# A change to a kernel

A Trainium2 kernel in raw Bass. Each change is traced through the code before it is run; then its result is given, and at the end why.

## The inputs

From the reference program:

~~~python
D_MODEL = 1024
BATCH = 1
SEQ = 512
DEPTH = 1
DEC_BATCH = 8
DEC_SEQ = 8
PAST_LEN = 1024
PAGE_SIZE = 128
C_CONV = 512
CONV_K = 31
N_HEADS = 8
N_KV = 2
HEAD_DIM = 64
HPG = N_HEADS // N_KV
CMP_BLOCK = 32
CMP_STRIDE = 16
CMP_RATIO = CMP_BLOCK // CMP_STRIDE
SEL_BLOCK = 64
N_SEL = 16
WINDOW = 512
Q_BLOCK = 128
ROPE_THETA = 10000.0
FORCE_BONUS = 1000.0
NEG_INF = -1e30
N_GROUPS = 4
EXP_PER_GROUP = 8
N_EXPERTS = N_GROUPS * EXP_PER_GROUP
TOP_K_IN_GROUP = 2
D_EXPERT = 128
EPS = 1e-6
KV_W = N_KV * HEAD_DIM
IN_SPLITS = (2 * C_CONV, N_HEADS * HEAD_DIM, KV_W, KV_W, KV_W, KV_W, KV_W, KV_W, 3 * N_HEADS, 2 * D_MODEL)
IN_COLS = sum(IN_SPLITS)
kernel_name = 'hybrid_conformer_nsa_hmoe_step'
~~~

The reference program's inputs, by name, type and shape:

~~~text
x_prompt: float32 [1, 512, 1024]
x_sample: float32 [8, 8, 1024]
cache_k_cmp: float32 [1, 80, 128, 2, 64]
cache_v_cmp: float32 [1, 80, 128, 2, 64]
cache_k_sel: float32 [1, 80, 128, 2, 64]
cache_v_sel: float32 [1, 80, 128, 2, 64]
state_k_win: float32 [1, 8, 512, 2, 64]
state_v_win: float32 [1, 8, 512, 2, 64]
state_conv: float32 [1, 8, 30, 512]
page_table: int32 [8, 8]
g_mix: float32 [1, 1024]
w_in: float32 [1, 1024, 4376]
w_dw: float32 [1, 31, 512]
b_dw: float32 [1, 512]
conv_norm_g: float32 [1, 512]
conv_norm_b: float32 [1, 512]
w_conv_out: float32 [1, 512, 1024]
w_ck1: float32 [1, 32, 64, 64]
b_ck1: float32 [1, 64]
w_ck2: float32 [1, 64, 64]
w_cv1: float32 [1, 32, 64, 64]
b_cv1: float32 [1, 64]
w_cv2: float32 [1, 64, 64]
w_nsa_out: float32 [1, 512, 1024]
w_o: float32 [1, 1024, 1024]
g_ffn: float32 [1, 1024]
w_rg: float32 [1, 1024, 4]
b_rg: float32 [1, 4]
w_re: float32 [1, 1024, 32]
b_re: float32 [1, 32]
w_gate: float32 [1, 32, 1024, 128]
w_up: float32 [1, 32, 1024, 128]
w_down: float32 [1, 32, 128, 1024]
g_final: float32 [1024]
~~~

## The kernel

This version passes the check below. Parts that the changes do not touch are left out, as marked.

~~~python
from contextlib import ExitStack
import numpy as np
import concourse.bass as bass
from concourse import mybir
F32 = mybir.dt.float32
BF16 = mybir.dt.bfloat16
I32 = mybir.dt.int32
U16 = mybir.dt.uint16
ALU = mybir.AluOpType
ACT = mybir.ActivationFunctionType
AX = mybir.AxisListType
P = 128
D = 1024
KD = D // P
SEQ, DB, DS = 512, 8, 8
NS_TOK = DB * DS
T = SEQ + NS_TOK
NT = (T + P - 1) // P
TS = [min(P, T - P * i) for i in range(NT)]
QT = SEQ // P
C = 512
CC = C // P
TAPS = 31
PAD = TAPS - 1
HD = 64
# ... lines 26 to 33 left out
WB = WIN // P
# ... lines 35 to 46 left out
EPS = 1e-6
NEG = -1e30
U0, Q0, KV0, NG0, MG0, NCOL = 0, 1024, 1536, 2304, 2328, 4376
KVN = MG0 - KV0
# ... lines 51 to 57 stand in the diff
          ("raw", 1, 2), ("raw", 1, 3), ("q", 2), ("raw", 1, 4), ("raw", 1, 5), ("rope", 1), ("raw", 1, 6), ("raw", 1, 7), ("own", 1), ("rope", 2),
          ("w1", 1), ("w1own", 1), ("q", 3), ("w2", 1), "w2own", ("rope", 3)]
J_ATT = len(ORDER)
ORDER += [("keys", 0, 0), ("keys", 0, 1)] + mg_jobs(0, 4) + ["mean"] + mg_jobs(4, 8) + [("keys", 0, 2)] + mg_jobs(8, 10) + ["var"] + mg_jobs(10, 24)
ORDER += [("small", 0), ("mg", 24), ("pcn", 0), ("mg", 25), ("imp", 0), ("mg", 26), ("head", 0), ("mg", 27)]
for p in range(DB // 2):
    more = p + 1 < DB // 2
    ORDER += [("sel", p)] + [("turn", p - 1)] * (p > 0) + [("keys", p + 1, n) for n in (2, 0, 1)] * more + [("small", p + 1)] * more + [("mg", 28 + p)]
    ORDER += [("pt", p), ("pt2", p)] + [("pcn", p + 1)] * more + [("out", p)] + [("imp", p + 1), ("head", p + 1)] * more
ORDER += [("turn", DB // 2 - 1)]
assert len(set(ORDER)) == len(ORDER)
JOB = {name: n for n, name in enumerate(ORDER)}
HOMES = {"sel": 0, "pt": 0, "small": 1, "pt2": 1, "imp": 1, "pcn": 2, "head": 2, "out": 3, "turn": 3}
PLACE, USED = [], [0] * SLOTS
for n, name in enumerate(ORDER):
# ... lines 73 to 77 left out
LATER = [USED[s] - len(range(s, len(ORDER), SLOTS)) for s in range(SLOTS)]
def home_of(j):
    return PLACE[j] if j < len(ORDER) else (j % SLOTS, j // SLOTS + LATER[j % SLOTS])
J_OUT = len(ORDER)
# ... lines 82 to 96 left out
def build(nc, a):
    o = a["outs"]
    with ExitStack() as ctx:
        def sem(name):
            return ctx.enter_context(nc.semaphore(name))
# ... lines 102 to 104 left out
        def slot(j):
            return ps[:, home_of(j)[0], :]
# ... lines 107 to 118 left out
        def claim(pe, j, it=None, per=0, after=()):
            wants = [want(x, it, per, 1) for x in after]
            if home_of(j)[1]:
                wants.append(want(j, it, per, 0))
            highest(pe, emptied, wants)
        def take(eng, *jobs, it=None, per=0):
            highest(eng, filled, [want(j, it, per, 1) for j in jobs])
        def result_of(eng, *jobs, it=None, per=0):
            highest(eng, emptied, [want(j, it, per, 1) for j in jobs])
        def fill(ins, j):
            ins.then_inc(filled[home_of(j)[0]], 1)
        def give(ins, j):
            ins.then_inc(emptied[home_of(j)[0]], 1)
# ... lines 132 to 135 left out
            def do(self, ins):
                self.n += 1
                ins.then_inc(self.s, 1)
                self.sync()
# ... lines 140 to 152 left out
        h = sb("h", [P, NT, D])
        xT = sb("xT", [P, KD, T])
        mgT = sb("mgT", [P, 2 * KD, T])
        keep1 = sb("keep1", [P, NT * KVN + NT * 2 * P])
# ... lines 157 to 162 left out
        ident = sb("ident", [P, P])
# ... lines 164 to 172 left out
        gmix = sb("gmix", [P, KD])
# ... lines 174 to 182 left out
        pmod = sb("pmod", [P, 4])
        ss = sb("ss", [P, 3, 8])
        rs = sb("rs", [P, 3, 8])
        mhalf = sb("mhalf", [P, 8])
# ... lines 187 to 212 left out
        wdw = cut(4000, CC, TAPS, base=k3)
# ... lines 214 to 216 left out
        kv = cut(0, NT, KVN, base=k1)
        rot = cut(NT * KVN, NT, 2, P, base=k1)
# ... lines 219 to 221 left out
        xs = cut(0, NT, D)
        wkv = cut(0, KD, KVN, base=mg_flat)
# ... lines 224 to 227 left out
        anew = cut(11648, CC, NS_TOK)
        wdr = cut(11904, C, parts=TAPS)
        cst = cut(12416, 2, C)
# ... lines 231 to 244 left out
        Pc = [cut(3584 + 256 * s, QT * NKV, STR_P) for s in range(2)]
# ... lines 246 to 269 left out
        wco = cut(0, CC, D, base=k1)
        wno = [cut(1024 * c, D, base=k2) for c in range(3)] + [cut(12700, D)]
        gfin = cut(3072, D, base=k2)
        mt = cut(11072, 2, T)
        wo = cut(0, KD, D)
        xs2 = cut(0, NT, D, base=k1)
# ... lines 276 to 287 left out
        ye = [cut(1024 * s, D, base=cv_flat) for s in range(2)]
        sil = [cut(2048 + P * s, P, base=cv_flat) for s in range(2)]
        xe = [cut(1024 * s, D, base=k2) for s in range(3)] + [cut(0, D, base=oT_flat)]
        hid = [cut(13312 + P * s, P) for s in range(2)]
        hidT = [cut(13568 + P * s, P) for s in range(2)]
        got = [cut(0, NT, D, base=k1), cut(0, NT, D)]
# ... lines 294 to 300 left out
        xT_flat = xT[:, :, :].rearrange("p a b -> p (a b)")
# ... lines 302 to 304 left out
        WU = D
        gu_homes = [(k3, 0), (k3, 2), (None, 10), (None, 0), (None, 2), (None, 5), (xT_flat, 0), (k1, 0), (k1, 2)]
        dn_homes = [(None, 8), (None, 9), (None, 12), (oT_flat, 1), (None, 4), (None, 7), (xT_flat, 2), (xT_flat, 3), (k1, 4)]
        HOMES_W = len(gu_homes)
        wgu = [cut(WU * n, 2, KD, P, base=b) for b, n in gu_homes]
        wdn = [cut(WU * n, D, base=b) for b, n in dn_homes]
# ... lines 311 to 317 stand in the diff
        s_xs = sem("s_xs")
        s_dve = sem("s_dve")
        s_act = sem("s_act")
# ... lines 321 to 409 left out
        w_in_v = a["w_in"][0].rearrange("(k p) n -> p k n", p=P)
# ... lines 411 to 433 left out
        idx_loads = [(pidx[n * 64:(n + 1) * 64, r:r + 1], pt[2 * r + n, :].unsqueeze(1).to_broadcast([NPG, 8]).unsqueeze(2)) for n in range(2) for r in range(DB // 2)]
        quad_pt = pt.rearrange("b (h p) -> p (b h)", h=2)
        idx_loads += [(pidx[n * 32:(n + 1) * 32, DB // 2:], quad_pt[n:n + 1, :].to_broadcast([32, 2 * DB])) for n in range(4)]
        ALL_CONST = 16 * len(consts)
        firsts = [(ident[:, :], a["c_ident"]), (mhalf[:, :], a["c_mhalf"]), (gmix[:, :], a["g_mix"].rearrange("l (k p) -> p (l k)", p=P))]
# ... lines 439 to 464 left out
        cbank, obank = ps[:, 3, 0:512], ps[:, 3, 512:1024]
        cscores = cbank[:, 0:QT * NKV * STR_P].rearrange("p (n k) -> p n k", k=STR_P)
        cstat = [stats[:, 16 * NU + 24 * c:16 * NU + 24 * c + 24].rearrange("p (s n) -> p s n", s=3) for c in range(HPG)]
# ... lines 468 to 477 stand in the diff
                col = U0 + (1 - n % 2) * C + n // 2 * P
                sp.dma_start(wring[n % 4], w_in_v[:, :, col:col + P]).then_inc(s_wring[n % 4], 16)
            def compress_weights(name):
                for r in range(2):
                    sp.dma_start(w1[:, :, r * HD:(r + 1) * HD],
# ... lines 483 to 489 stand in the diff
                glu_weights(n)
            wqv = a["w_in"][0, :, Q0:Q0 + C].rearrange("(k p) (g c e) -> p k g c e", p=P, g=NKV, c=HPG)
            for c in range(HPG):
# ... lines 493 to 497 left out
            def mg_weights(n):
                if n >= 3:
                    take(sp, JOB["mg", 2 * n - 5])
                sp.dma_start(wmg[n % 3], w_in_v[:, :, MG0 + n * P:MG0 + (n + 1) * P]).then_inc(s_wmg[n % 3], 16)
# ... lines 502 to 542 left out
            for i in range(QT):
                sp.dma_start(h[:, i, :], a["x_prompt"][0, i * P:(i + 1) * P, :]).then_inc(s_x, 16)
            sp.dma_start(h[0:NS_TOK, QT, :], a["x_sample"].rearrange("b t d -> (b t) d")).then_inc(s_x, 16)
# ... lines 546 to 552 left out
            def down(x, e=None):
                sp.dma_start(wdn[x % HOMES_W].unsqueeze(1), a["w_down"][0, expert_of(x) if e is None else e].rearrange("e f n -> f e n")).then_inc(s_wd[x % HOMES_W], 16)
            take(sp, J_OUT - 1)
            sp.dma_start(wo, a["w_o"][0].rearrange("(k p) n -> p k n", p=P)).then_inc(s_wo, 16)
            sp.dma_start(gfin, a["g_final"].rearrange("(o n) -> o n", o=1).to_broadcast([P, D])).then_inc(s_gfin, 16)
# ... lines 558 to 564 left out
            sp.dma_start(brow[:, 0:NG], a["b_rg"].to_broadcast([P, NG])).then_inc(s_wr, 16)
            sp.dma_start(brow[:, NG:NR], a["b_re"].to_broadcast([P, NE])).then_inc(s_wr, 16)
            sp.dma_start(tri, a["c_tri"]).then_inc(s_wr, 16)
            sp.dma_start(cidx, a["c_idx"].to_broadcast([P, N_CIDX])).then_inc(s_wr, 16)
# ... lines 569 to 571 left out
            def rows_kept(i):
                sp.wait_ge(s_xs, NT + i + 1)
                sp.dma_start(a["xscratch"][i * P:i * P + TS[i], :], xs2[0:TS[i], i, :]).then_inc(s_scat, 16)
            for i in range(QT):
# ... lines 576 to 581 left out
            for i in range(QT, NT):
# ... lines 583 to 644 left out
            for i in range(NT):
                for n in range(2):
                    sp.dma_start(got[n][0:TS[i], i, :], a["yscratch"][n * T + i * P:n * T + i * P + TS[i], :]).then_inc(s_got[i], 16)
            for i in range(NT):
                sp.wait_ge(s_final, i + 1)
                if i < QT:
                    sp.dma_start(o["y_prompt"][0, i * P:(i + 1) * P, :], h[:, i, :]).then_inc(s_out, 16)
                else:
                    sp.dma_start(o["y_sample"].rearrange("b t d -> (b t) d"), h[0:NS_TOK, i, :]).then_inc(s_out, 16)
# ... lines 654 to 657 left out
            sp.wait_ge(s_moved, 16 * 3)
        def on(t, i):
            return slice(0, TS[i])
        def halves(x):
# ... lines 662 to 671 stand in the diff
                c = slice(i, i + 1)
                st.do(nc.gpsimd.tensor_scalar(rs[:, n, c], ss[:, n, c], 1.0 / D, EPS, ALU.mult, ALU.add))
                nc.gpsimd.tensor_tensor(rs[:, n, c], rs[:, n, c], mhalf[:, c], ALU.pow).then_inc(s_pow, 1)
        def spread(copy, how, j, u):
# ... lines 676 to 688 left out
        def _(pool):
            st = Steps(pool, s_pool)
            nc.gpsimd.memset(ss[:, :, :], 1.0).then_inc(s_pads, 1)
            nc.gpsimd.memset(aP[:, :, 0:PAD], 0.0).then_inc(s_pads, 1)
            nc.gpsimd.memset(pre, 0.0).then_inc(s_pads, 1)
# ... lines 694 to 701 stand in the diff
            for name, st_name in (("k_win_s", "state_k_win"), ("v_win_s", "state_v_win")):
# ... lines 703 to 708 stand in the diff
                x = kv[r, i, 2 * P:6 * P].rearrange("p (s x) -> p s x", x=2 * P)[:, :, 0:P].rearrange("p s (g h e) -> p s g h e", g=NKV, h=2)
                y = rot[r, i, :, :].rearrange("p s (g h e) -> p s g h e", g=NKV, h=2)
                full = [TS[i], 2, NKV, 32]
                for g in range(NKV):
                    co = cosR[r, i, :].unsqueeze(1).to_broadcast([TS[i], 2, 32])
                    si = sinR[r, i, :].unsqueeze(1).to_broadcast([TS[i], 2, 32])
# ... lines 715 to 720 left out
                    ins = nc.gpsimd.tensor_tensor(y[:, :, g, 1, :], t0, t1, ALU.add)
# ... lines 722 to 726 left out
                rope(i)
            pool.wait_ge(s_idx, 16 * len(idx_loads))
            nc.gpsimd.tensor_scalar(gidx[:, 0:DB // 2], pidx[:, 0:DB // 2], float(PAGE // 16), pmod[:, 0:1], ALU.mult, ALU.add)
            st.do(nc.gpsimd.tensor_scalar(gidx[:, DB // 2:], pidx[:, DB // 2:], float(PAGE // 4), pmod[:, 1:2], ALU.mult, ALU.add))
# ... lines 731 to 737 stand in the diff
                rope(i)
            def new_inputs(c):
                result_of(pool, JOB["ga", c])
                nc.gpsimd.tensor_copy(aS[:, c, :, PAD:], anew[:, c, :].rearrange("p (b t) -> p b t", t=DS)).then_inc(s_anew, 1)
            pool.wait_ge(s_rope, NT)
            pool.dma_start(tok(o["k_sel_p"]), rot[:, 0:QT, 0, :]).then_inc(s_kvout, 16)
            pool.dma_start(tok(o["v_sel_p"]), kv[:, 0:QT, 3 * P:4 * P]).then_inc(s_kvout, 16)
            pool.dma_start(tok(o["k_win_p"]), rot[:, 0:QT, 1, :]).then_inc(s_kvout, 16)
            pool.dma_start(tok(o["v_win_p"]), kv[:, 0:QT, 5 * P:6 * P]).then_inc(s_kvout, 16)
            S64 = slice(0, NS_TOK)
            for name, src in (("k_cmp_s", kv[S64, QT, 0:P]), ("v_cmp_s", kv[S64, QT, P:2 * P]),
                              ("k_sel_s", rot[S64, QT, 0, :]), ("v_sel_s", kv[S64, QT, 3 * P:4 * P])):
                pool.dma_start(rows(o[name]), src).then_inc(s_kvout, 16)
            for b in range(DB):
                rb = slice(b * DS, (b + 1) * DS)
                pool.dma_start(o["k_win_s"][0, b, WIN - DS:WIN].rearrange("t g d -> t (g d)"), rot[rb, QT, 1, :]).then_inc(s_kvout, 16)
                pool.dma_start(o["v_win_s"][0, b, WIN - DS:WIN].rearrange("t g d -> t (g d)"), kv[rb, QT, 5 * P:6 * P]).then_inc(s_kvout, 16)
# ... lines 755 to 761 left out
            pool.dma_start(a["gscratch"], gates[S64, QT, :]).then_inc(s_gsw, 16)
            pool.wait_ge(s_gsw, 16)
            for b in range(DB):
                src = a["gscratch"][b * DS:(b + 1) * DS, :].rearrange("t (h r) -> h t r", r=3)
                pool.dma_start(gS[(b % 2) * 64:(b % 2) * 64 + 64, b // 2, :], src).then_inc(s_gs, 16)
# ... lines 767 to 778 left out
            result_of(pool, JOB["cso"])
# ... lines 780 to 797 left out
            def queries_of(pair):
                y, z = qbd[pair % 2], kdyn[pair % 2]
                for s in range(2):
                    for g in range(NKV):
                        src = qs[:, s, :, pair * 2 * DS:(pair + 1) * 2 * DS].rearrange("p c (b t) -> p b c t", b=2)
                        dst = y[:, s, :, g * HPG * DS:(g + 1) * HPG * DS].rearrange("p b (c t) -> p b c t", t=DS)
                        nc.gpsimd.tensor_scalar(dst, src, pmod[:, 2 + g:3 + g], None, ALU.mult).then_inc(s_qbd, 1)
# ... lines 805 to 833 left out
            scales_by_tile(pool, st, 1)
# ... lines 835 to 840 left out
            def rows_out(p):
                result_of(pool, J_MOE + 4 * p + 2, J_MOE + 4 * p + 3)
# ... lines 843 to 859 left out
            scales_by_tile(pool, st, 2)
        @block.scalar
        def _(act):
# ... lines 863 to 876 stand in the diff
            for i in range(NT):
                j = JOB["kv", i]
                take(act, j)
                if i < QT:
                    give(nc.scalar.activation(kv[:, i, :], slot(j)[:, 0:KVN], ACT.Copy), j)
                else:
                    half = KVN // 2
                    nc.scalar.activation(kv[0:NS_TOK, i, 0:half], slot(j)[0:NS_TOK, 0:half], ACT.Copy)
                    give(nc.scalar.activation(kv[0:NS_TOK, i, half:], slot(j)[NS_TOK:P, 512:512 + half], ACT.Copy), j)
                if i == QT - 1:
                    result_of(act, j)
                    act.dma_start(tok(o["k_cmp_p"]), kv[:, 0:QT, 0:P]).then_inc(s_kcout, 16)
                    act.dma_start(tok(o["v_cmp_p"]), kv[:, 0:QT, P:2 * P]).then_inc(s_kcout, 16)
            result_of(act, JOB["kv", QT])
            for i in range(NT):
                nc.scalar.activation(gates[on(kv, i), i, :], kv[on(kv, i), i, 6 * P:KVN], ACT.Sigmoid).then_inc(s_gates, 1)
            def gate_sigmoid(c):
                j = JOB["gs", c]
                take(act, j)
                if c >= 2:
                    result_of(act, JOB["ga", c - 2])
                give(nc.scalar.activation(halves(sg[c % 2]), tokens(j), ACT.Sigmoid), j)
            def spread_raw(n, *us):
                for u in us:
                    j = JOB["raw", n, u]
                    take(act, j)
                    give(spread(nc.scalar.activation, (ACT.Copy,), j, u), j)
            def spread_raw_own(n):
                j = JOB["own", n]
                take(act, j)
                give(spread_own(nc.scalar.activation, (ACT.Copy,), j), j)
            def upper_halves(n):
                j = JOB["w1", n]
                take(act, j)
                nc.scalar.activation(upper[:, :, 0:STR_S], slot(j)[HD:P, :].rearrange("p (g n) -> p g n", g=NKV), ACT.Copy).then_inc(s_upper, 1)
                j = JOB["w1own", n]
                take(act, j)
                nc.scalar.activation(upper[:, :, STR_S:STR], slot(j)[HD:P, 0:2 * STR_P].rearrange("p (g n) -> p g n", g=NKV), ACT.Copy).then_inc(s_upper, 1)
            def compress_silu(n):
                result_of(act, JOB["w1", n], JOB["w1own", n])
                nc.scalar.activation(upper, pre, ACT.Silu).then_inc(s_silu, 1)
            def queries(c):
                j = JOB["q", c]
                take(act, j)
                nc.scalar.activation(halves(qT[:, c, :]), tokens(j), ACT.Copy, scale=HD ** -0.5)
                give(nc.scalar.activation(qs[:, 0, c, :], tokens(j)[:, 1, T // 2 - NS_TOK:], ACT.Copy, scale=HD ** -0.5), j)
# ... lines 923 to 932 left out
            nc.scalar.activation(cso[0:PAD, 0, :], slot(j)[0:PAD, 0:C], ACT.Copy)
            give(nc.scalar.activation(cso[0:NS_TOK, 1, :], slot(j)[0:NS_TOK, C:2 * C], ACT.Copy), j)
# ... lines 935 to 948 left out
            give(nc.scalar.activation(vcS[:, :, :].rearrange("p b n -> p (b n)"), slot(j)[0:HD, :], ACT.Copy), j)
            def merge_gate(n, src):
                half = T // 2
                return nc.scalar.activation(mgT[:, n // 2, (n % 2) * half:(n % 2 + 1) * half], src[:, 0:half], ACT.Sigmoid)
# ... lines 953 to 971 left out
            def cmp_turned(c):
# ... lines 973 to 975 left out
                nc.scalar.activation(PcT, cbank[0:2 * STR_P, :], ACT.Copy).then_inc(s_cpt, 1)
            def probs_turned(u):
# ... lines 978 to 981 left out
                nc.scalar.activation(x.prob_t[:, 1, 0:x.width], turned[1][:, 0:x.width], ACT.Copy).then_inc(s_pt[1], 1)
            def heads_out(c):
                act.wait_ge(s_pv, (c + 1) * PER_C)
                nc.scalar.activation(oT[:, c, 0:SEQ], obank, ACT.Copy).then_inc(s_oT, 1)
# ... lines 986 to 1013 left out
            def cmp_turned(pair):
                j = JOB["pcn", pair]
                take(act, j)
                give(nc.scalar.activation(pcT[0:NCS, :], slot(j)[0:NCS, 0:P], ACT.Copy), j)
# ... lines 1018 to 1021 left out
            give(nc.scalar.activation(halves(rstd), tokens(j), ACT.Copy), j)
# ... lines 1023 to 1032 left out
            give(nc.scalar.activation(halves(rstd), tokens(j), ACT.Copy), j)
# ... lines 1034 to 1037 left out
            for c in range(CC):
                act.wait_ge(s_cn, c + 1)
                nc.scalar.activation(cv[:, c, :], cv[:, c, :], ACT.Silu, scale=cng[:, c:c + 1], bias=cnb[:, c:c + 1]).then_inc(s_silc, 1)
# ... lines 1041 to 1045 left out
            def sample_pair(pair):
# ... lines 1047 to 1061 left out
                nc.scalar.activation(PTs[:, 8:12, :].rearrange("p a b -> p (a b)"), slot(j)[:, 0:512], ACT.Copy)
                nc.scalar.activation(PTn[0:DS, 0:2, :].rearrange("p a b -> p (a b)"), slot(j)[0:DS, 512:768], ACT.Copy)
                give(nc.scalar.activation(PTn[0:NCS, 2, :], slot(j)[0:NCS, 768:896], ACT.Copy), j)
# ... lines 1065 to 1068 left out
            for i in range(NT):
                result_of(act, JOB["wo", i])
                nc.scalar.activation(xs2[on(h, i), i, :], h[on(h, i), i, :], ACT.Square, accum_out=ss[on(h, i), 1, i:i + 1]).then_inc(s_sq, 1)
# ... lines 1072 to 1075 left out
            def activate(p):
                j = J_MOE + 4 * p
                take(act, j + 1)
                if p >= 2:
                    result_of(act, j - 7)
                nc.scalar.activation(sil[p % 2], slot(j + 1)[:, 0:F], ACT.Silu).then_inc(s_sil, 1)
            def results(p):
# ... lines 1083 to 1085 left out
                for half in range(2):
                    take(act, j + 2 + half)
                    give(nc.scalar.activation(ye[p % 2][:, half * 512:(half + 1) * 512], slot(j + 2 + half)[:, 0:512], ACT.Copy), j + 2 + half)
# ... lines 1089 to 1099 left out
            for i in range(NT):
                act.wait_ge(s_hy, i + 1)
                nc.scalar.activation(got[0][on(h, i), i, :], h[on(h, i), i, :], ACT.Square, accum_out=ss[on(h, i), 2, i:i + 1]).then_inc(s_sq, 1)
        @block.vector
# ... lines 1104 to 1117 stand in the diff
                result_of(dve, JOB["gs", c])
                half = T // 2
                V.tensor_tensor(aP[:, c, PAD:PAD + half], tokens(j)[:, 0, :], sg[c % 2][:, 0:half], ALU.mult)
                V.tensor_tensor(aP[:, c, PAD + half:], tokens(j)[:, 1, 0:SEQ - half], sg[c % 2][:, half:SEQ], ALU.mult)
# ... lines 1122 to 1126 left out
            def tap(c, k):
                if k == 0:
                    result_of(dve, JOB["ga", c])
                    V.tensor_scalar(cv[:, c, 0:SEQ], aP[:, c, 0:SEQ], wdw[:, c, 0:1], bdw[:, c:c + 1], ALU.mult, ALU.add).then_inc(s_tap[c], 1)
                else:
                    dve.wait_ge(s_tap[c], k)
                    V.scalar_tensor_tensor(cv[:, c, 0:SEQ], aP[:, c, k:k + SEQ], wdw[:, c, k:k + 1], cv[:, c, 0:SEQ], ALU.mult, ALU.add).then_inc(s_tap[c], 1)
# ... lines 1134 to 1144 left out
            def conv_sample(t0, t1):
                if t0 == 0:
                    dve.wait_ge(s_anew, CC)
                    result_of(dve, JOB["ga", CC - 2], JOB["ga", CC - 1])
                weights = wdw[:, :, :].unsqueeze(2).to_broadcast([P, CC, DB, TAPS])
# ... lines 1150 to 1160 left out
            def compress_pre(n):
# ... lines 1162 to 1165 left out
                for g in range(NKV):
                    lo = slot(j)[0:HD, g * 512:(g + 1) * 512].rearrange("p (b n) -> p b n", b=DB)
                    last = V.scalar_tensor_tensor(pre[:, g, 0:STR_S].rearrange("p (b n) -> p b n", b=DB)[:, :, 0:NCS], lo[:, :, 0:NCS], b1[:, n:n + 1],
# ... lines 1169 to 1177 left out
            def rotated(c):
                j = JOB["rope", c]
                result_of(dve, JOB["q", c])
# ... lines 1181 to 1183 left out
                result_of(dve, j)
                V.tensor_tensor(qrot[:, c, :], qtmp[:, 0, 0:SEQ], qtmp[:, 1, 0:SEQ], ALU.add).then_inc(s_qrot, 1)
                st.do(V.tensor_tensor(qs[:, 1, c, :], qtmp[:, 0, SEQ:T], qtmp[:, 1, SEQ:T], ALU.add))
            j = JOB["cst"]
# ... lines 1188 to 1192 left out
            j = JOB["wdw"]
            take(dve, j)
            give(V.tensor_copy(wdw[:, :, :].rearrange("p c k -> p (c k)"), slot(j)[:, 0:CC * TAPS]), j)
            dve.wait_ge(s_const, ALL_CONST)
# ... lines 1197 to 1200 left out
            result_of(dve, JOB["cst"], JOB["wdw"])
# ... lines 1202 to 1310 left out
            def drop_least(pair):
# ... lines 1312 to 1314 left out
                result_of(dve, j)
# ... lines 1316 to 1320 left out
            def selected_maxima(pair):
                j, x, v = JOB["sel", pair], imp[pair % 2], sv[pair % 2]
                take(dve, j)
                for hf in range(2):
                    sl = slot(j)[:, hf * 512:(hf + 1) * 512].rearrange("p (r b n) -> p r b n", r=4, n=16)
                    dropped = x[:, 4, hf * 8:(hf + 1) * 8].unsqueeze(1).unsqueeze(3).to_broadcast([P, 4, 8, 16])
                    ins = V.tensor_tensor(sl, sl, dropped, ALU.add)
# ... lines 1328 to 1331 left out
            def scaled(pair):
# ... lines 1333 to 1339 left out
                for lo, hi, c in ((0, PAST, 1), (PAST, PAST + WIN, 2), (CMP0 - 2 * DS, CMP0 - DS, 1), (CMP0 - DS, CMP0, 2), (CMP0, PW, 0)):
                    V.tensor_scalar(x[:, lo:hi], x[:, lo:hi], v[:, 32 + c:33 + c], None, ALU.mult).then_inc(s_scaled, 1)
            def turned_out(pair):
# ... lines 1343 to 1345 left out
                for g in range(NKV):
                    r = slice(g * HD, (g + 1) * HD)
                    src = slot(j)[r, 0:P].rearrange("p (b x) -> p b x", b=2)[:, :, g * 32:(g + 1) * 32].rearrange("p b (c t) -> p b c t", t=DS)
                    last = V.tensor_copy(oT[r, :, at:at + 2 * DS].rearrange("p c (b t) -> p b c t", t=DS), src)
# ... lines 1350 to 1352 left out
            result_of(dve, j)
            for c in range(CC):
                V.tensor_tensor(cv[:, c, :], cv[:, c, :], rstd, ALU.subtract).then_inc(s_xc, 1)
            result_of(dve, JOB["var"])
            V.tensor_scalar(rstd, rstd, EPS, None, ALU.add).then_inc(s_eps, 1)
# ... lines 1358 to 1394 left out
            for m in range(KD):
# ... lines 1396 to 1400 left out
                take(dve, j + 1)
                give(V.tensor_tensor(halves(mt[:, 1, :]), tokens(j + 1), halves(mgT[:, KD + m, :]), ALU.mult), j + 1)
                result_of(dve, j)
# ... lines 1404 to 1413 stand in the diff
                if i < QT:
                    give(V.tensor_tensor(h[:, i, :], h[:, i, :], slot(j), ALU.add), j)
                else:
                    V.tensor_tensor(h[0:NS_TOK, i, 0:512], h[0:NS_TOK, i, 0:512], slot(j)[0:NS_TOK, 0:512], ALU.add)
                    give(V.tensor_tensor(h[0:NS_TOK, i, 512:], h[0:NS_TOK, i, 512:], slot(j)[NS_TOK:P, 512:], ALU.add), j)
            def normed_turned(i):
                j, n = JOB["n2", i], TS[i]
                take(dve, j)
                g = gffn[:, :].unsqueeze(2).to_broadcast([P, KD, n])
                give(V.tensor_tensor(xT[:, :, i * P:i * P + n], slot(j).rearrange("p (k c) -> p k c", c=P)[:, :, 0:n], g, ALU.mult), j)
# ... lines 1424 to 1456 left out
            result_of(dve, JOB["lg", NT - 1])
            lgG, lgE = lg[:, :, 0:NG], lg[:, :, NG:NR].rearrange("p t (g e) -> p t g e", g=NG)
            v3 = lambda n, w: rt[:, n, 0:NT * w].rearrange("p (t w) -> p t w", w=w)
            wide = lambda x, w: x.to_broadcast([P, NT, w])
            def first_best(best, eq, x, w, idx, out):
                st.do(V.tensor_reduce(best[:, :, 0], x, AX.X, ALU.max))
                st.do(V.tensor_tensor(eq, x, wide(best, w), ALU.is_equal))
                ib = idx.unsqueeze(1).to_broadcast([P, NT, w])
# ... lines 1465 to 1471 left out
            st.do(V.tensor_tensor(pick, lgE, gsel.unsqueeze(3).to_broadcast([P, NT, NG, EPG]), ALU.mult))
# ... lines 1473 to 1486 left out
            for oh, out in ((oh1, first), (oh2, second)):
                st.do(V.tensor_tensor(by_e(out), gsel.unsqueeze(3).to_broadcast([P, NT, NG, EPG]),
                                      oh.unsqueeze(2).to_broadcast([P, NT, NG, EPG]), ALU.mult))
# ... lines 1490 to 1494 left out
            result_of(dve, J_POS)
# ... lines 1496 to 1504 left out
            st.do(V.tensor_tensor(over, total.unsqueeze(2).to_broadcast([P, NE, MAX_OVER]), limits.unsqueeze(1).to_broadcast([P, NE, MAX_OVER]), ALU.is_gt))
# ... lines 1506 to 1508 left out
            src = 0
            for step in (1, 2, 4, 8, 16):
                st.do(V.tensor_tensor(run[1 - src][:, 16:16 + NE], run[src][:, 16:16 + NE], run[src][:, 16 - step:16 - step + NE], ALU.add))
                src = 1 - src
            ends = run[src][:, 16:16 + NE]
# ... lines 1514 to 1521 left out
            st.do(V.tensor_tensor(prod.rearrange("p (c x) -> p c x", c=2), both.rearrange("p (c x) -> p c x", c=2),
                                  before.unsqueeze(1).to_broadcast([P, 2, NT * NE]), ALU.mult))
            st.do(V.tensor_reduce(at, prod_t, AX.X, ALU.add))
            for out, by_expert in ((row, e_row), (jump, shift)):
                st.do(V.tensor_tensor(prod_t, both.rearrange("p (t e) -> p t e", e=NE), by_expert.unsqueeze(1).to_broadcast([P, 2 * NT, NE]), ALU.mult))
# ... lines 1527 to 1531 left out
            wide_at = lambda x, w: x.unsqueeze(2).to_broadcast([P, 2 * NT, w])
            st.do(V.memset(passed[:, :, NBLK:], 0.0))
            st.do(V.tensor_tensor(passed[:, :, 0:NBLK], wide_at(slot_at, NBLK), edges.unsqueeze(1).to_broadcast([P, 2 * NT, NBLK]), ALU.is_ge))
            st.do(V.tensor_reduce(block_no, passed[:, :, 0:NBLK], AX.X, ALU.add))
            st.do(V.scalar_tensor_tensor(block_no, block_no, -float(BR), slot_at, ALU.mult, ALU.add))
            V.tensor_tensor(in_row, rows64.unsqueeze(1).to_broadcast([P, 2 * NT, BR]), wide_at(block_no, BR), ALU.is_equal).then_inc(s_onehot, 1)
# ... lines 1538 to 1540 left out
            st.do(V.tensor_tensor(owner, ends.unsqueeze(1).to_broadcast([P, N_OVER, NE]), blocks.unsqueeze(2).to_broadcast([P, N_OVER, NE]), ALU.is_le))
# ... lines 1542 to 1547 left out
            result_of(dve, J_INV)
# ... lines 1549 to 1554 left out
            def put_rows(p):
                j = J_MOE + 4 * p
                take(dve, *([j, j - 7] if p >= 2 else [j]))
                g = gffn2[:, :].unsqueeze(2).to_broadcast([P, KD, P])
# ... lines 1559 to 1577 left out
            experts(0, NUSUAL)
            dve.wait_ge(s_eid, 2)
            more = more_blocks(dve)
            with dve.If(more < NE):
# ... lines 1582 to 1588 stand in the diff
                r = on(h, i)
                dve.wait_ge(s_got[i], 32)
                st.do(V.scalar_tensor_tensor(h[r, i, :], got[0][r, i, :], rt[r, 15, i:i + 1], h[r, i, :], ALU.mult, ALU.add))
                V.scalar_tensor_tensor(h[r, i, :], got[1][r, i, :], rt[r, 16, i:i + 1], h[r, i, :], ALU.mult, ALU.add).then_inc(s_hy, 1)
                if i:
                    final(i - 1)
            final(NT - 1)
        @block.tensor
# ... lines 1597 to 1609 stand in the diff
                    for k in range(n_k):
# ... lines 1611 to 1627 stand in the diff
                    for k in range(KD):
                        for b in range(2):
# ... lines 1630 to 1635 stand in the diff
            for c in range(CC):
                for half in range(2):
                    at = (c // 2) * 512 + (c % 2) * 240 + half * 120
                    last = tr(slot(j)[:, at:at + 120], cst[0:120, half, c * P:(c + 1) * P], ident[0:120, 0:120])
            fill(last, j)
            j = JOB["wdw"]
            claim(pe, j)
            for c in range(CC):
                last = tr(slot(j)[:, c * TAPS:(c + 1) * TAPS], wdr[:, c * P:(c + 1) * P], ident[0:TAPS, 0:TAPS])
            fill(last, j)
            def glu(name, c):
                n = 2 * c + ("gs", "ga").index(name)
                pe.wait_ge(s_wring[n % 4], 16 * (n // 4 + 1))
                project(JOB[name, c], lambda k: wring[n % 4][:, k, :], xT, KD)
            def keys_turned(s):
                j = JOB["kt", s]
                claim(pe, j)
                pe.wait_ge(s_rope, NT)
                for i in range(NT):
                    last = tr(slot(j)[:, i * P:i * P + TS[i]], rot[on(h, i), i, s, :], ident[on(h, i), on(h, i)])
                fill(last, j)
            def raw_turned(n, *us):
                for u in us:
# ... lines 1659 to 1662 left out
                    claim(pe, j)
                    for k in range(KD):
                        last = tr(slot(j)[:, k * P:(k + 1) * P], raw[r % 2][:, (u % 2) * KD + k, :], ident[:, :])
                    fill(last, j)
            def own_turned(n):
                j = JOB["own", n]
                src = (raw[0], raw_own)[n]
                pe.wait_ge(*((s_raw[0], 48) if n == 0 else (s_own, 16)))
                claim(pe, j)
                for k in range(16):
                    last = tr(slot(j)[:, k * STR_P:(k + 1) * STR_P], src[0:STR_P, k, :], ident[0:STR_P, 0:STR_P])
                fill(last, j)
            def compress_first(n):
                j = JOB["w1", n]
                pe.wait_ge(s_w1, 32 * (n + 1))
                result_of(pe, *[JOB["raw", n, u] for u in range(4, DB)], JOB["own", n])
                claim(pe, j)
# ... lines 1680 to 1682 left out
                fill(last, j)
                j = JOB["w1own", n]
                claim(pe, j)
# ... lines 1686 to 1688 left out
                fill(last, j)
            def queries(c):
                pe.wait_ge(s_wq[c], 32)
                project(JOB["q", c], lambda k: wq[c][:, k, :], xT, KD)
            def rotated(c):
                j = JOB["rope", c]
                result_of(pe, JOB["q", c])
                claim(pe, j)
                for b in range(2):
                    last = mm(tokens(j)[:, b, :], perm[:, :], halves(qT[:, c, :])[:, b, :], start=True, stop=True)
                fill(last, j)
# ... lines 1700 to 1717 left out
            claim(pe, j)
            for c in range(CC):
                result_of(pe, JOB["ga", c])
            for c in range(CC):
                tr(slot(j)[0:PAD, c * P:(c + 1) * P], aP[:, c, SEQ:SEQ + PAD], ident[:, :])
                last = tr(slot(j)[0:NS_TOK, C + c * P:C + (c + 1) * P], anew[:, c, :], ident[:, :])
            fill(last, j)
            own_turned(0)
            pe.wait_ge(s_const, ALL_CONST)
# ... lines 1727 to 1732 left out
            claim(pe, j)
# ... lines 1734 to 1850 left out
            def keys(pair, *ns):
                for n in ns:
# ... lines 1853 to 1855 left out
                    for p in range(NPG):
                        src = kraw[n][:, p, :] if n < 2 else kwraw[:, p // WB, p % WB, :]
# ... lines 1858 to 1999 left out
            def normed_turned(i):
                j, n = JOB["n2", i], TS[i]
                pe.wait_ge(s_xs, NT + i + 1)
# ... lines 2003 to 2056 left out
            def hidden(p):
                pe.wait_ge(s_hid, p + 1)
                tr(slot(J_MOE + 4 * p + 1)[:, 512:512 + P], hid[p % 2], ident[:, :]).then_inc(s_hidT, 1)
# ... lines 2060 to 2138 left out
def kernel(**inputs):
# ... lines 2140 to 2148 left out
    args["gscratch"] = nc.dram_tensor("gscratch", (NS_TOK, 3 * NH), F32).ap()
# ... lines 2150 to 2153 left out
~~~

## The check

Each version is built for the chip and then run in the instruction-level simulator with its race detector on. The run must end, and the outputs must be finite and agree with the reference within bounds. A version can fail by a data race, a semaphore race, a deadlock, NaN or inf, wrong values, a read of memory that it has not written, or a refusal by the build. The simulator fills memory that was never written with NaN and refuses most reads of bytes that still belong to an earlier tile.

## Change 1, to the kernel above

~~~diff
--- before.py
+++ after.py
@@ -51,7 +51,7 @@
 SLOTS = 4
 def mg_jobs(n0, n1):
     return [("mg", n) for n in range(n0, n1)]
-ORDER = [("norm", k) for k in range(KD)] + [("kv", i) for i in range(NT)] + ["cst", "wdw"]
+ORDER = [("norm", 0), ("norm", 1), ("kv", 0), ("norm", 2), ("norm", 3), ("kv", 1), ("norm", 4), ("kv", 2), ("kv", 3), ("kv", 4), "cst", "wdw"]
 ORDER += [("gs", 0), ("ga", 0), ("raw", 0, 0), ("kt", 0), ("gs", 1), ("raw", 0, 1), ("ga", 1), ("raw", 0, 2), ("kt", 1),
           ("gs", 2), ("raw", 0, 3), ("ga", 2), ("raw", 0, 4), ("gs", 3), ("raw", 0, 5), ("ga", 3), ("raw", 0, 6), ("raw", 0, 7), "cso"]
 ORDER += [("own", 0), ("q", 0), ("w1", 0), ("w1own", 0), ("raw", 1, 0), ("raw", 1, 1), ("q", 1), ("w2", 0), ("rope", 0),
@@ -311,7 +311,8 @@
         s_first = sem("s_first")
         s_const = sem("s_const")
         s_x = sem("s_x")
-        s_wkv = sem("s_wkv")
+        s_x_tile = [sem(f"s_x_tile{i}") for i in range(NT)]
+        s_wkv = [sem(f"s_wkv{n}") for n in range(KD // 2)]
         s_wring = [sem(f"s_wring{s}") for s in range(4)]
         s_sq = sem("s_sq")
         s_pow = sem("s_pow")
@@ -468,10 +469,9 @@
         @block.sync
         def _(sp):
             for i in range(QT):
-                sp.dma_start(h[:, i, :], a["x_prompt"][0, i * P:(i + 1) * P, :]).then_inc(s_x, 16)
-            sp.dma_start(h[0:NS_TOK, QT, :], a["x_sample"].rearrange("b t d -> (b t) d")).then_inc(s_x, 16)
-            sp.wait_ge(s_x, 16 * NT)
-            sp.dma_start(wkv, w_in_v[:, :, KV0:KV0 + KVN]).then_inc(s_wkv, 16)
+                sp.dma_start(h[:, i, :], a["x_prompt"][0, i * P:(i + 1) * P, :]).then_inc(s_x_tile[i], 16)
+                sp.dma_start(wkv[:, 2 * i:2 * i + 2, :], w_in_v[:, 2 * i:2 * i + 2, KV0:KV0 + KVN]).then_inc(s_wkv[i], 16)
+            sp.dma_start(h[0:NS_TOK, QT, :], a["x_sample"].rearrange("b t d -> (b t) d")).then_inc(s_x_tile[QT], 16)
             sp.dma_start(wdr, a["w_dw"][0]).then_inc(s_cst, 16)
             sp.dma_start(cst[0:120, :, :], a["state_conv"][0].rearrange("(a b) k c -> (b k) a c", a=2)).then_inc(s_cst, 16)
             def glu_weights(n):
@@ -483,7 +483,7 @@
                                  a[name][0, r * 16:(r + 1) * 16].rearrange("(j q) d e -> (q d) j e", q=2)).then_inc(s_w1, 16)
             for n in range(4):
                 glu_weights(n)
-            take(sp, JOB["norm", KD - 1])
+            take(sp, JOB["norm", NT - 1])
             compress_weights("w_ck1")
             for n in range(4, 2 * CC):
                 take(sp, JOB[("gs", "ga")[n % 2], n // 2 - 2])
@@ -662,10 +662,6 @@
             return x.rearrange("p (b n) -> p b n", b=2)
         def tokens(j):
             return halves(slot(j))[:, :, 0:T // 2]
-        def scales(pool, st, n):
-            pool.wait_ge(s_sq, NT * (n + 1))
-            st.do(nc.gpsimd.tensor_scalar(rs[:, n, 0:NT], ss[:, n, 0:NT], 1.0 / D, EPS, ALU.mult, ALU.add))
-            nc.gpsimd.tensor_tensor(rs[:, n, 0:NT], rs[:, n, 0:NT], mhalf[:, 0:NT], ALU.pow).then_inc(s_pow, 1)
         def scales_by_tile(pool, st, n):
             for i in range(NT):
                 pool.wait_ge(s_sq, NT * n + i + 1)
@@ -694,8 +690,9 @@
             nc.gpsimd.memset(kcB[:, :], 0.0).then_inc(s_pads, 1)
             nc.gpsimd.memset(vcB[:, :], 0.0).then_inc(s_pads, 1)
             pool.wait_ge(s_first, 16 * len(firsts))
-            scales(pool, st, 0)
-            pool.wait_ge(s_const, ALL_CONST)
+            scales_by_tile(pool, st, 0)
+            for n in range(KD // 2):
+                pool.wait_ge(s_wkv[n], 16)
             for dst, src in idx_loads:
                 with nc.allow_non_contiguous_dma(reason="a few words"):
                     pool.dma_start(dst, src).then_inc(s_idx, 16)
@@ -703,6 +700,7 @@
                 pool.dma_start(o[name][0, :, 0:WIN - DS].rearrange("b r g d -> b (r g d)"),
                                a[st_name][0, :, DS:WIN].rearrange("b r g d -> b (r g d)")).then_inc(s_moved, 16)
             pool.dma_start(o["conv_s"][0, :, 0:PAD - DS, :], a["state_conv"][0, :, DS:PAD, :]).then_inc(s_moved, 16)
+            pool.wait_ge(s_const, ALL_CONST)
             def rope(i):
                 result_of(pool, JOB["kv", i])
                 r = on(h, i)
@@ -731,7 +729,7 @@
             def strides(n, r):
                 pool.indirect_dma_start(raw[r % 2].rearrange("p a b -> p (a b)"), None, strides_of[("cache_k_cmp", "cache_v_cmp")[n]],
                                         bass.IndirectOffsetOnAxis(ap=gidx[:, r:r + 1], axis=0)).then_inc(s_raw[r % 2], 16)
-            take(pool, JOB["norm", KD - 1])
+            take(pool, JOB["norm", NT - 1])
             strides(0, 0)
             strides(0, 1)
             for i in range(2, NT):
@@ -863,14 +861,10 @@
             for dst, src in firsts:
                 with nc.allow_non_contiguous_dma(reason="small vectors, once"):
                     act.dma_start(dst, src).then_inc(s_first, 16)
-            act.wait_ge(s_x, 16 * NT)
             act.wait_ge(s_pads, 1)
             for i in range(NT):
+                act.wait_ge(s_x_tile[i], 16)
                 nc.scalar.activation(xs[on(xs, i), i, :], h[on(h, i), i, :], ACT.Square, accum_out=ss[on(ss, i), 0, i:i + 1]).then_inc(s_sq, 1)
-            for k in range(1, KD, 2):
-                j = JOB["norm", k]
-                take(act, j)
-                give(nc.scalar.activation(xT[:, k, :], slot(j)[:, 0:T], ACT.Copy, scale=gmix[:, k:k + 1]), j)
             for dst, src in consts:
                 with nc.allow_non_contiguous_dma(reason="small vectors, once"):
                     act.dma_start(dst, src).then_inc(s_const, 16)
@@ -1104,14 +1098,24 @@
         def _(dve):
             st = Steps(dve, s_dve)
             V = nc.vector
-            dve.wait_ge(s_pow, 1)
-            for i in range(NT):
+            def row_scaled(i):
+                dve.wait_ge(s_pow, i + 1)
                 r = on(h, i)
                 V.tensor_scalar(xs[r, i, :], h[r, i, :], rs[r, 0, i:i + 1], None, ALU.mult).then_inc(s_xs, 1)
-            for k in range(0, KD, 2):
-                j = JOB["norm", k]
+            def row_turned(i):
+                j, n = JOB["norm", i], TS[i]
                 take(dve, j)
-                give(V.tensor_scalar(xT[:, k, :], slot(j)[:, 0:T], gmix[:, k:k + 1], None, ALU.mult), j)
+                g = gmix[:, :].unsqueeze(2).to_broadcast([P, KD, n])
+                give(V.tensor_tensor(xT[:, :, i * P:i * P + n], slot(j).rearrange("p (k c) -> p k c", c=P)[:, :, 0:n], g, ALU.mult), j)
+            row_scaled(0)
+            row_scaled(1)
+            row_turned(0)
+            row_scaled(2)
+            row_turned(1)
+            row_scaled(3)
+            row_scaled(4)
+            for i in (2, 3, 4):
+                row_turned(i)
             def gated(c):
                 j = JOB["ga", c]
                 take(dve, j)
@@ -1404,10 +1408,10 @@
                 result_of(dve, j + 1)
                 V.tensor_tensor(xT[:, m, :], mt[:, 0, :], mt[:, 1, :], ALU.add).then_inc(s_merged, 1)
             def scaled(i):
-                dve.wait_ge(s_pow, 1 + i + 1)
+                dve.wait_ge(s_pow, NT + i + 1)
                 r = on(h, i)
                 V.tensor_scalar(xs2[r, i, :], h[r, i, :], rs[r, 1, i:i + 1], None, ALU.mult).then_inc(s_xs, 1)
-            dve.wait_ge(s_x, 16 * 2 * NT)
+            dve.wait_ge(s_x, 16 * NT)
             def merged_out(i):
                 j = JOB["wo", i]
                 take(dve, j)
@@ -1582,7 +1586,7 @@
                 experts(NUSUAL, NPAIR)
             dve.wait_ge(s_gfin, 16)
             def final(i):
-                dve.wait_ge(s_pow, 1 + NT + i + 1)
+                dve.wait_ge(s_pow, 2 * NT + i + 1)
                 r = on(h, i)
                 V.scalar_tensor_tensor(h[r, i, :], h[r, i, :], rs[r, 2, i:i + 1], gfin[r, :], ALU.mult, ALU.mult).then_inc(s_final, 1)
             for i in range(NT):
@@ -1597,13 +1601,6 @@
         def _(pe):
             mm = nc.tensor.matmul
             tr = nc.tensor.transpose
-            def norm_transposes(j0, src):
-                for k in range(KD):
-                    claim(pe, j0 + k)
-                    for i in range(NT):
-                        n = TS[i]
-                        last = tr(slot(j0 + k)[:, i * P:i * P + n], src[0:n, i, k * P:(k + 1) * P], ident[0:n, 0:n])
-                    fill(last, j0 + k)
             def project(j, weights, x, n_k):
                 claim(pe, j)
                 for b in range(2):
@@ -1611,17 +1608,22 @@
                         last = mm(tokens(j)[:, b, :], weights(k), halves(x[:, k, :])[:, b, :], start=k == 0, stop=k == n_k - 1)
                 fill(last, j)
             pe.wait_ge(s_first, 16 * len(firsts))
-            pe.wait_ge(s_xs, NT)
-            norm_transposes(JOB["norm", 0], xs)
-            for k in range(KD - 4, KD):
-                result_of(pe, JOB["norm", k])
-            pe.wait_ge(s_wkv, 16)
-            for i in range(NT):
+            def row_turned(i):
+                j, n = JOB["norm", i], TS[i]
+                pe.wait_ge(s_xs, i + 1)
+                claim(pe, j)
+                for k in range(KD):
+                    last = tr(slot(j)[:, k * P:k * P + n], xs[0:n, i, k * P:(k + 1) * P], ident[0:n, 0:n])
+                fill(last, j)
+            def keys_values(i):
                 j = JOB["kv", i]
+                result_of(pe, JOB["norm", i])
                 claim(pe, j)
                 if i < QT:
                     for lo, hi in ((0, 512), (512, KVN)):
                         for k in range(KD):
+                            if i == 0 and lo == 0 and k % 2 == 0:
+                                pe.wait_ge(s_wkv[k // 2], 16)
                             last = mm(slot(j)[:, lo:hi], xT[:, k, i * P:(i + 1) * P], wkv[:, k, lo:hi], start=k == 0, stop=k == KD - 1)
                 else:
                     half = KVN // 2
@@ -1630,6 +1632,15 @@
                             last = mm(slot(j)[b * NS_TOK:(b + 1) * NS_TOK, b * 512:b * 512 + half], xT[:, k, SEQ:T], wkv[:, k, b * half:(b + 1) * half],
                                       start=k == 0, stop=k == KD - 1)
                 fill(last, j)
+            row_turned(0)
+            row_turned(1)
+            keys_values(0)
+            row_turned(2)
+            row_turned(3)
+            keys_values(1)
+            row_turned(4)
+            for i in (2, 3, 4):
+                keys_values(i)
             j = JOB["cst"]
             pe.wait_ge(s_cst, 32)
             claim(pe, j)
~~~

### Trace

**Step 1, the hunks.**
- ORDER head: eight "norm" jobs become five, interleaved with "kv". The list is 3 shorter.
- Semaphores: s_x_tile[0..4] is new and s_wkv becomes four.
- Sync: h tiles and wkv pieces alternate, and the wait on s_x goes.
- Sync and Pool: `take` moves from norm 7 to norm 4.
- `scales` is removed and `scales_by_tile(pool, st, 0)` is used.
- Pool: four s_wkv waits are added, and the s_const wait moves below the index loads and copies.
- Scalar: one wait per tile, no xT evacuations, and the consts DMAs issue earlier.
- Vector: `row_scaled` and `row_turned` write xs and xT per tile.
- Waits: s_pow thresholds and the s_x threshold are renumbered.
- Tensor: transposes per tile, and kv interleaved.

**Step 2, slots.** If unhomed jobs go by n % 4 (lines 73 to 77 are left out), the placement is norm0:0, norm1:1, kv0:2, norm2:3, norm3:0, kv1:1, norm4:2, kv2:3, kv3:0, kv4:1, cst:2, wdw:3. The Tensor queue runs `row_turned(0), row_turned(1), keys_values(0), row_turned(2), row_turned(3), keys_values(1), row_turned(4)`, then kv 2, 3, 4, cst and wdw. That is exactly ORDER. Each claim waits for the previous tenant of its slot, so the emptied increments by Vector (norm) and Scalar (kv) on one slot come one after another. No wait can be met by a different increment.

**Step 3, can the interleave lock?** Vector runs xs0, xs1, turn0, xs2, turn1, xs3, xs4, turn2, 3, 4.
- Tensor norm0 needs s_xs 1 and norm1 needs 2. kv0 needs norm0 emptied, and turn0 needs only norm0 filled.
- norm2 needs s_xs 3, which follows turn0. norm3 needs slot 0 empty (turn0) and s_xs 4, which follows turn1; turn1 needs norm1, already filled.
- kv1 needs slot 1 empty, by turn1.
- norm4 needs kv0 emptied by Scalar, which after its squares only issues DMAs before `take(act, j)`.
- kv2 needs norm2 emptied, kv3 norm3, and kv4 kv1.

Every wait points backwards, so there is no cycle here.

**Step 4, the scale chain.** Scalar waits `s_x_tile[i], 16`, squares tile i and raises s_sq to i+1. Pool waits `NT * n + i + 1`, which is 1, 3 and 5 for the first, middle and last tiles. It writes column i of rs over 128 partitions. ss was memset to 1.0, so rows 64 to 127 of column 4 are written. Scalar's wait on s_pads covers that memset before accum_out. Pool raises s_pow to i+1 and Vector waits `i + 1`. Vector's read of h and its overwrite of the Square output in xs both follow through this chain. s_first reaches Vector through Pool, so gmix has landed too.

**Step 5, later thresholds.** After phase 0, s_pow is 5. Phase 1 gives 6..10, waited as `NT + i + 1`. Phase 2 gives 11..15, waited as `2 * NT + i + 1`. s_x now counts only the reload: five DMAs, 80, waited as `16 * NT`. Only the full sum is awaited, so partial DMA increments do not matter. s_sq and s_xs keep five per phase, so `NT + i + 1` on s_xs stands.

**Step 6, does every wkv piece land before its read?** The sync loop has QT = 4 trips and fills k pairs 0-1, 2-3, 4-5 and 6-7, each with its own semaphore. Tensor waits at k = 0, 2, 4, 6 in tile 0, lo = 0. The 512..792 columns and all later tiles follow those waits on the same queue. wkv holds 8*792 = 6336 words, inside mgT's 9216. Extra Pool waits on s_wkv are met by unconditional loads.

**Step 7, shapes and banks.** Transpose k writes `slot(j)[:, k*P:k*P+n]`: k = 0 columns 0..127, k = 3 384..511, k = 7 896..1023. No output crosses a 512-column bank. Tile 4 has n = 64 and Vector reads only `[:, :, 0:n]`, so the unwritten halves are not read. Output `xT[:, :, 512:576]` and g `[P, KD, 64]` match. The Vector instruction has one PSUM tensor input and one from SBUF, which the Trainium skill's PSUM page permits. In the norm jobs, Vector and Tensor use a slot only through fill and give, so the two banks of a slot are never shared at once.

**Step 8, xT.** kv i reads only columns of tile i after `result_of(pe, JOB["norm", i])`. Vector may meanwhile write tile i+1, which is disjoint. The glu projections read all 576 columns, but Tensor has by then waited for all five norm jobs. The removed four-job result_of is replaced.

**Step 9, reuse of xs.** norm4 filled means all earlier transposes completed, since the Trainium skill says matmuls complete in program order. w1 and raw loads wait for it, so any overlap with xs is covered as to Tensor's reads, and Vector's writes of xs precede those.

**Step 10, work that now runs earlier.** Consts formerly followed norm 7. They now issue after the squares. The index loads no longer follow s_const. rope(0) can run while xs tiles 2 to 4 live. Could their targets lie in xs at words 0..5119? rot and kv are in keep1, while gmix, mhalf and pmod are own tiles. The places of cosR, pidx, t0 and t1 are left out, so this stays open. rope reads cosR and sinR below the moved `pool.wait_ge(s_const, ALL_CONST)`, and pmod is read later still, so the reads themselves are ordered.

**Step 11, the shift by three.** J_ATT goes from 59 to 56 by count of the printed list. cbank stays at slot 3, and HOMES fixes sel, pt and others. LATER is recomputed: for j past the end, j // 4 plus LATER gives USED[s] on first use, so counts stay continuous. Whether attention's claims cover all slots under the rotation is left out. Claims by `home_of` adapt to it. The eight extra semaphores (5 + 4 - 1) need room, and the full count is not printed.

**Step 12, weighing.** No printed line yields a fault. The riskiest new access is Tensor's read of a tile of xT while other tiles are being written, closed by `result_of(pe, JOB["norm", i])`. The remaining doubt is a race through unseen overlays with xs, then the shifted slots. The forecast is a pass.

Verdict before the run: it passes the check (chance of passing: 77 in 100).

### Result

The version passed the check. It also gave the right result on a Trainium2 chip.

## Why change 1 passed

A near version read memory that it had not written, or went out of bounds:

~~~text
RuntimeError: Attempt to read data for sbuf tensor pmod (id: 36) accessed memory that's uninitialized
~~~

From that version to this one:

~~~diff
--- before.py
+++ after.py
@@ -701,4 +701,5 @@
                                a[st_name][0, :, DS:WIN].rearrange("b r g d -> b (r g d)")).then_inc(s_moved, 16)
             pool.dma_start(o["conv_s"][0, :, 0:PAD - DS, :], a["state_conv"][0, :, DS:PAD, :]).then_inc(s_moved, 16)
+            pool.wait_ge(s_const, ALL_CONST)
             def rope(i):
                 result_of(pool, JOB["kv", i])
~~~

The weak place is the moved wait on the constants. `firsts` carries only `ident`, `mhalf` and `gmix`; the list of `consts` is left out, but the near version lacks only the wait on `s_const` and stopped on `pmod`, which places the load of `pmod` in `consts`. Scalar issues `consts` on its own queue after the five squares, each DMA adding 16 to `s_const`.

Pool reads `pmod[:, 0:1]` and `pmod[:, 1:2]` in the two `gidx` instructions, and `pmod[:, 2+g:3+g]` in `queries_of`. The wait just before the `gidx` pair, `pool.wait_ge(s_idx, 16 * len(idx_loads))`, counts only Pool's own index loads and says nothing of `s_const`.

The change takes `pool.wait_ge(s_const, ALL_CONST)` away before the index loads and puts it back before `def rope(i)`. Everything between needs no constant: those lines are DMAs into `pidx` and DRAM-to-DRAM copies. All reads of `cosR`, `sinR` and `pmod` stand below it.

The near version differs by that one line, and its run stopped on uninitialized `pmod`; the reading instruction is likely the first `gidx` one.

The rule comes from the code and the DMA page: only the full completion count shows that data has landed. `ALL_CONST = 16 * len(consts)` is the full sum. The rest of the reordering holds because each Tensor `kv` job waits on its own `norm` job, and each `wkv` piece has its own semaphore.

The trace in hindsight. The forecast was right. Step 10 decided it: it placed the reads of `cosR`, `sinR` and `pmod` below the moved wait. Step 12 ranked the tile-wise read of `xT` as riskier and did not name this wait.

The counts hold: 15 jobs became 12, `J_ATT` went from 59 to 56, `wkv` is 8*792 = 6336 words, and the semaphores grew by 8.

Steps 2, 10 and 11 rested on left-out lines: the placement loop, the places of `pidx` and of the rotation temporaries, and the semaphore total. The pass settles the doubts about overlays and shifted slots for the simulator, and the build settles the semaphore total. The chip run gave the right result, which alone does not exclude a rare race.

To carry over. When a wait on a constants semaphore is moved down a queue, list every constant that queue reads, see which semaphore its load raises, and check that each read still stands below the wait; a nearby wait on another semaphore, such as `s_idx`, does not cover it when the work that raises that semaphore was issued on another engine's queue than the constant's load and without having waited for that load.
